# A change to a kernel

A Trainium2 kernel in raw Bass. Each change is traced through the code before it is run; then its result is given, and at the end why.

## The inputs

From the reference program:

~~~python
D_MODEL = 1024
BATCH = 1
SEQ = 512
DEPTH = 4
N_MIXERS = 3
EXPAND = 2
D_INNER = EXPAND * D_MODEL
POOL_WINDOWS = (2, 4, 8, 16)
N_POOL_GROUPS = len(POOL_WINDOWS)
POOL_GROUP = D_INNER // N_POOL_GROUPS
CONV_WIDTH = 3
N_HEADS = 16
QK_NOPE_DIM = 128
QK_ROPE_DIM = 64
V_HEAD_DIM = D_INNER // N_HEADS
Q_LORA_RANK = 384
KV_LORA_RANK = 256
MLA_IN_DIM = Q_LORA_RANK + KV_LORA_RANK + QK_ROPE_DIM + D_INNER
ATTN_SCALE = (QK_NOPE_DIM + QK_ROPE_DIM) ** -0.5
ROPE_BASE = 10000.0
Q_BLOCK = 128
NORM_EPS = 1e-6
MAX_POS_OFFSET = 1024
N_POOL = (DEPTH + 2) // 3
N_CONV = (DEPTH + 1) // 3
N_MLA = DEPTH // 3
DEPTH_2 = 2
CHUNK = 64
EPS = 1e-6
ROPE_THETA = 10000.0
SB_HEAD_DIM = 64
SB_WIDTH = D_MODEL // 2
SB_HEADS = SB_WIDTH // SB_HEAD_DIM
DF_HEAD_DIM = 64
DF_WIDTH = D_MODEL - SB_WIDTH
DF_HEADS = DF_WIDTH // (2 * DF_HEAD_DIM)
MIX_WIDTH = SB_WIDTH + DF_WIDTH
PROJ_WIDTH = 3 * SB_WIDTH + 3 * DF_WIDTH
D_FF = 4 * D_MODEL
_drawn_inputs = setup_inputs
def setup_inputs(seed=0):
    out = dict(first_inputs(seed))
    for name, value in second_inputs(seed + 1).items():
        if name != "x":
            out[name + "_2"] = value
    return out
def setup_inputs(seed=0):
    import zlib
    import numpy as np
    out = dict(_drawn_inputs(seed))
    spreads = {}
    factors = {'pool_scale': 3.173,
     'mla_norm': 8.0,
     'mla_q_norm': 8.0,
     'mla_kv_norm': 8.0,
     'attn_norm_2': 4.046,
     'subln_norm_2': 7.638,
     'lam_q2_2': 8.0,
     'mlp_norm_2': 3.677,
     'final_norm_2': 2.827}
    for name, (base, spread) in spreads.items():
        noise = np.random.default_rng([zlib.crc32(name.encode()), seed]).standard_normal(out[name].shape)
        drawn = base * np.exp(spread * noise) if base else spread * noise
        out[name] = __import__('jax').numpy.asarray(drawn.astype(out[name].dtype))
    for name, factor in factors.items():
        out[name] = (out[name] * factor).astype(out[name].dtype)
    return out
~~~

## The kernel

This version passes the check below. Parts that the changes do not touch are left out, as marked.

~~~python
import itertools
import math
from contextlib import ExitStack
import numpy as np
import concourse.bass as bass
from concourse import mybir
F32 = mybir.dt.float32
F32R = mybir.dt.float32r
I32 = mybir.dt.int32
ALU = mybir.AluOpType
ACT = mybir.ActivationFunctionType
AXX = mybir.AxisListType.X
S = 512
NT = 8
WN = 1024
NRAW = 4
NSPLIT = 3
LOOK = 2
# ... lines 19 to 38 left out
NVEC = _at
C_ID, C_ONE, C_CAUS, C_CHUNK, C_INV, C_CNT, C_SGN, C_EPS = (
    0, 128, 256, 384, 512, 513, 513 + 64, 513 + 65)
NCONST = 513 + 66
KOFF = (0, 512, 896, 1152)
# ... lines 44 to 57 left out
TURN_BANKS = (2, 3, 4, 5, 6, 7, 0, 1)
BACK_BANKS = (4, 5, 6, 7, 2, 3, 4, 5)
# ... lines 60 to 65 stand in the diff
WEIGHT_OF = {"Q1": "A11", "W5": "S1", "Q6": "S2", "Q2": "A12", "Q7": "S3", "Q3": "S4", "Q4": "A22"}
CHAIN_OF = {"Q1": "A", "W5": "C", "Q6": "A", "Q2": "B", "Q7": "A", "Q3": "C", "Q4": "A"}
CHAIN_BEFORE = {"Q6": "Q1", "Q7": "Q6", "Q4": "Q7", "Q3": "W5"}
CHAIN_LAST = ("Q2", "Q3", "Q4")
POST = {"Q1": (0, 0, 1), "W5": (1, 1, -1), "Q6": (0, 1, 1), "Q2": (0, 0, 1), "Q7": (1, 1, -1), "Q3": (0, 1, 1),
        "Q4": (1, 0, -1)}
# ... lines 72 to 78 stand in the diff
    def said(self, *a, **k):
        return self
# ... lines 81 to 85 left out
        self.do = handle
        self.sems = sems
        self.past = {}
    def wait_ge(self, name, value):
        if value > self.past.get(name, 0):
            self.past[name] = value
            self.do.wait_ge(self.sems[name], value)
class Counts:
# ... lines 94 to 98 left out
    def mark(self, name, *results, by=1):
        self.total[name] += by
        for r in results:
            assert r not in self.value or r[0] in ("accfree", "wfree", "stored"), r
            self.value[r] = (name, self.total[name])
        return self.sems[name], by
    def at(self, *result):
        if self.known is None:
# ... lines 107 to 115 stand in the diff
        flips.append((len(units), on))
    def out_units(name, w, rb, first=0):
# ... lines 118 to 127 left out
            if g % 2:
                out_units(f"po{j}", D[f"pool_out{j}"], g // 2)
# ... lines 130 to 138 stand in the diff
    add(("kr",), D["mla_lat"][:, 5120:5632], 512, True)
    for i in range(3):
# ... lines 141 to 182 left out
    for n, u in enumerate(units):
        on = False
        for at, now in flips:
# ... lines 186 to 194 stand in the diff
        i = next(count) % 4 if i is None else i
        table[key] = (i, last[i])
        last[i] = key
    def several(keys):
        for key in keys:
# ... lines 200 to 215 left out
    for i2 in range(8):
# ... lines 217 to 238 left out
        for key, i in (
                (("pj", l, "sq", 0), 0), (("pj", l, "sk", 0), 1), (("sw", l, "dq", 0), 2), (("t1", l, "dq", 0), 3),
                (("sw", l, "dk", 0), 0), (("t1", l, "dk", 0), 1), (("pj", l, "sq", 1), 2), (("sw", l, "dk", 1), 3),
                (("t1", l, "dk", 1), 0), (("pj", l, "sk", 1), 1), (("sw", l, "dk", 2), 2), (("sw", l, "dq", 1), 3),
                (("t1", l, "dk", 2), 1), (("t1", l, "dq", 1), 0), (("sw", l, "dq", 2), 2), (("rs", l, 0), 3),
                (("rt", "df", l, 0), 0), (("sw", l, "dq", 3), 1), (("t1", l, "dq", 2), 0), (("t1", l, "dq", 3), 3),
# ... lines 245 to 256 left out
def program(nc, D, out):
    ctx = ExitStack()
    with ctx:
        def sb(name, cols, dt=F32, parts=128):
            return ctx.enter_context(nc.sbuf_tensor(name, [parts, cols], dt))
        x = [sb(f"x{i}", S) for i in range(8)]
        XH = [sb(f"xh{i}", S, F32R) for i in range(8)]
        XL = [sb(f"xl{i}", S, F32R) for i in range(8)]
        YH = [sb(f"yh{i}", S, F32R) for i in range(8)]
        YL = [sb(f"yl{i}", S, F32R) for i in range(8)]
        g_at = nc.sbuf_base
        G = [sb(f"g{i}", S, F32R) for i in range(20)]
        sets_at = nc.sbuf_base
# ... lines 270 to 272 left out
        def over(name, cols, at, dt=F32):
            return nc.alloc_sbuf_tensor_at(name, [128, cols], dt, offset=at)
# ... lines 275 to 277 left out
        RB = {"A11": over("a11", 2048, g_at + 16384), "A12": over("a12", 2048, g_at + 24576),
              "A21": over("a21", 2048, sets_at + 20480), "A22": over("a22", 2048, sets_at + 28672),
# ... lines 280 to 286 stand in the diff
        R = sb("r", S)
        OB = sb("ob", S)
        ACC = sb("acc", S)
        COS = sb("cos", S)
        SIN = sb("sin", S)
        const = sb("const", NCONST)
        vec = sb("vec", NVEC)
        onesr = sb("onesr", 128, F32R)
        trir = sb("trir", 128, F32R)
        identr = sb("identr", 128, F32R)
        hidden = sb("hidden", 128, F32R)
# ... lines 298 to 304 stand in the diff
        ident = const[:, C_ID:C_ID + 128]
        ones = const[:, C_ONE:C_ONE + 128]
# ... lines 307 to 310 left out
        def vcol(name, i):
            return vec[:, VEC[name] + i:VEC[name] + i + 1]
        def sc(base, i, n=1):
            return small[:, base + i:base + i + n]
        def temp(*key):
            n = temps[key][0]
            return TF[n][:, PAD:PAD + S]
        def shifted(key, d):
            return TF[temps[key][0]][:, PAD - d:PAD + S - d]
        place = {}
        def ps(*key):
            return PS[place.get(key, 0)]
# ... lines 323 to 338 left out
        CD, CR2 = X1[:, 0:S], X1[:, S:2 * S]
# ... lines 340 to 342 left out
        CV = (S1[:, 0:S], S1[:, S:2 * S])
        CB = (S2[:, 0:S], S2[:, S:2 * S])
        R1 = SETS[1][0][:, 0:S]
        LAM, GS = small[:, 60:61], small[:, 61:62]
        def linit(l):
            return 0.8 - 0.6 * math.exp(-0.3 * l)
        def sum_parts(use):
# ... lines 350 to 355 stand in the diff
            return raw[slots[n][0]], ("raw", n)
        def zblock(half, tb):
# ... lines 358 to 364 left out
        def pe_program(handle, c):
# ... lines 366 to 369 left out
            def use(i, key):
                if ring[1][i] is not None:
                    pe.wait_ge(*at("psfree", *ring[1][i]))
# ... lines 373 to 375 left out
            def bank(*key):
                i = ring[0].pop(0)
                ring[0].append(i)
                return use(i, key)
            def unit_ready(n):
                pe.wait_ge(*at("wlo", n))
                return WH[n % NSPLIT], WL[n % NSPLIT]
            def mm3(o, lh, ll, rh_, rl_, start, stop):
                pe.do.matmul(o, lh, rh_, start=start, stop=False)
                pe.do.matmul(o, lh, rl_, start=False, stop=False)
                return pe.do.matmul(o, ll, rh_, start=False, stop=stop)
            def mm3_on(o, lh, ll, rh_, rl_, stop):
                pe.do.matmul(o, lh, rh_, start=False, stop=False, skip_group_check=True)
                pe.do.matmul(o, lh, rl_, start=False, stop=False, skip_group_check=True)
                return pe.do.matmul(o, ll, rh_, start=False, stop=stop, skip_group_check=True)
            def gemm8(key, h, l, ready=None, norm=None):
                n = unit[key]
                wh, wl = unit_ready(n)
# ... lines 394 to 404 left out
            def out_proj(name, rb, first=0):
                for m in range(first, 8):
                    gemm8((name, rb, m), YH, YL, (lambda k: ("yl", name, rb, k)) if m == first else None)
# ... lines 408 to 473 left out
            def pool_layer(j, st):
                for g in range(4):
# ... lines 476 to 482 left out
                    for i2 in range(2):
                        n = unit["grp", j, g, i2]
                        wh, wl = unit_ready(n)
                        for ii in range(2):
                            b = bank("grp", j, g, 2 * i2 + ii)
                            for k in range(4):
# ... lines 489 to 491 left out
                                gh, gl = G[(g % 2) * 8 + k], G[(g % 2) * 8 + 4 + k]
                                mm = mm3(b[:, :], wh[:, cc], wl[:, cc], gh[:, :], gl[:, :], k == 0, k == 3)
# ... lines 494 to 502 stand in the diff
                        xgemm(1, "cz", i)
                    if i2 % 4 == 3:
                        out_proj("co", i2 // 4)
            def turn_probs(src, key):
                for kbs, k0, n in TP:
# ... lines 508 to 514 left out
                    mm.then_inc(*mark("group", ("mm", "tp") + key + (kbs[0],)))
# ... lines 516 to 521 left out
            def mla_layer():
                def q_up(key, n, cols):
                    wh, wl = unit_ready(n)
# ... lines 525 to 529 left out
                def k_up(h, n, c0):
                    wh, wl = unit_ready(n)
# ... lines 532 to 983 left out
        def own_temp(e, at, *key):
            before = temps[key][1]
            if before is not None:
                e.wait_ge(*at("tfree", *before))
            return temp(*key)
        QUARTERS = ((0, 32), (32, 0), (64, 96), (96, 64))
        def act_program(handle, c):
# ... lines 991 to 1010 left out
            def taking(*key):
                weights(unit[key] + LOOK)
            def high(dst, src, need, done, scale=None):
                act.wait_ge(*at(*need))
                if scale is None:
                    act.do.activation(dst, src, ACT.Copy).then_inc(*mark("act", done))
                else:
                    act.do.activation(dst, src, ACT.Copy, scale=scale).then_inc(*mark("act", done))
# ... lines 1019 to 1067 left out
            def out_proj(name, rb, done=None, first=0):
                for m in range(first, 8):
                    taking(name, rb, m)
                    if done:
                        done(m)
            def y_high(name, rb, k, src, need, rows=slice(0, 128), done=None):
                if rb:
                    act.wait_ge(*at("mm", name, rb - 1, 7))
                high(YH[k][rows, :], src, need, done or ("yh", name, rb, k))
            def pool_layer(j, st, done):
                for g in range(4):
                    for i in range(4):
# ... lines 1080 to 1085 left out
                        if g > 1:
                            act.wait_ge(*at("mm", "grp", j, g - 2, 3))
                        pooled = temp("B2" if g % 2 == 0 else "B1", j, g, i)
                        high(G[(g % 2) * 8 + i][:, :], pooled, ("pooled", j, g, i), ("gh", j, g, i))
                    for i in range(4):
                        weights(unit["z", j, g, i] + 3)
                        act.wait_ge(*at("zr", j, g, i))
                        act.do.activation(PZ[i], PZ[i], ACT.Silu).then_inc(*mark("act", ("zs", j, g, i)))
# ... lines 1094 to 1099 left out
            def sines():
                for dst, nm in ((SIN, "sin"), (COS, "cos")):
# ... lines 1102 to 1128 stand in the diff
                key = (l, name, k) if name else (l, k)
                for qd, o in QUARTERS:
                    a = act.do.activation(sw[qd:qd + 32, :], src[o:o + 32, :], ACT.Copy)
                a.then_inc(*mark("act", ("sw",) + key))
            def turn_high(dst, key, need, before=None):
                if before:
                    act.wait_ge(*at(*before))
# ... lines 1136 to 1291 left out
                        act.do.activation(R[:, :], ps("rb")[:, :], ACT.Copy).then_inc(
                            *mark("act", ("rstd", 6), ("psfree", "rb")))
# ... lines 1294 to 1313 left out
                    swap(l, nm, h, ps(nm, l, h), ("mm", nm, l, h))
# ... lines 1315 to 1547 left out
                def t_high(q, k):
                    high(TT[k][:, 0:1024], TS[:, :], ("tsum", q, k), ("tth", q, k))
# ... lines 1550 to 1630 left out
        def dve_program(handle, c):
# ... lines 1632 to 1634 left out
            def mine():
                return "dve", c.total["dve"]
            def weights(n):
                while made[0] <= min(n, len(units) - 1):
                    k = made[0]
                    made[0] += 1
                    _, ncol, dup, on_pool = units[k]
# ... lines 1642 to 1655 left out
            def taking(*key):
                weights(unit[key] + LOOK)
            def low(dst, src, h, need, *done):
                dve.wait_ge(*at(*need))
                dve.do.tensor_tensor(dst, src, f(h), ALU.subtract).then_inc(*mark("dve", *done))
# ... lines 1661 to 1663 left out
            def recip_root(use, dst):
# ... lines 1665 to 1667 left out
                dve.wait_ge(*at("root", use))
                dve.do.reciprocal(dst, temp(*rt_key(use))).then_inc(
# ... lines 1670 to 1673 left out
            def scaled(dst, st, key, *done):
                dve.wait_ge(*at("mm", *key))
                dve.wait_ge(*at("rstd", st))
                dve.do.tensor_tensor(dst, ps(*key)[:, :], R[:, :], ALU.mult).then_inc(
                    *mark("dve", ("psfree",) + key, *done))
            def x_low(st, m):
                low_scaled(XL[m][:, :], x[m][:, :], XH[m][:, :], vcol(NORMS[st], m), ("xh", st, m), ("xl", st, m))
            def add_out(m, key, *done):
# ... lines 1682 to 1691 stand in the diff
                        low_scaled(XL[m][:, :], x[m][:, :], XH[m][:, :], vcol("attn_norm0", m), ("xh", 4, m),
                                   ("xl", 4, m))
            def load():
                weights(0)
                dve.wait_ge(*at("vec"))
# ... lines 1697 to 1701 left out
                dve.wait_ge(*at("const"))
# ... lines 1703 to 1705 left out
                dve.do.tensor_scalar(hidden[:, :], m_before, 1.0, -NEG, ALU.subtract, ALU.mult).then_inc(
                    *mark("dve", ("ones",)))
            def pool_layer(j, st, out_st):
                sc_name = f"pool_scale{j}"
                for g in range(4):
                    w = 2 ** (g + 1)
                    for i in range(4):
# ... lines 1713 to 1722 left out
                        for d in range(g + 1):
                            dst = (names[d % 2],) + key
# ... lines 1725 to 1747 left out
                    for i2 in range(2):
                        taking("grp", j, g, i2)
                        for i in (2 * i2, 2 * i2 + 1):
                            key = (j, g, i)
                            t = own_temp(dve, at, "gy", *key)
                            dve.wait_ge(*at("mm", "grp", *key))
                            dve.wait_ge(*at("zs", *key))
                            dve.do.scalar_tensor_tensor(t, ps("grp", *key)[:, :], vcol(sc_name, 4 * g + i), PZ[i],
                                                        ALU.mult, ALU.mult).then_inc(
                                *mark("dve", ("gy",) + key, ("psfree", "grp") + key))
                            yi = (g % 2) * 4 + i
                            low(YL[yi][:, :], t, YH[yi][:, :], ("yh", f"po{j}", g // 2, yi),
                                ("yl", f"po{j}", g // 2, yi), ("tfree", "gy") + key)
# ... lines 1761 to 1773 stand in the diff
                            *mark("dve", ("psfree", "cc", i)))
                        taking("ch", i)
                        t = own_temp(dve, at, "ch", i)
                        dve.wait_ge(*at("mm", "ch", i))
# ... lines 1778 to 1791 stand in the diff
                            dve.wait_ge(*at("czy", i - 2))
                        dve.do.tensor_tensor(CB[i % 2], ps("cb", i)[:, :], CV[i % 2], ALU.mult).then_inc(
                            *mark("dve", ("cb", i), ("psfree", "cb", i)))
# ... lines 1795 to 1810 stand in the diff
                    dve.wait_ge(*at(*n))
                dve.do.tensor_tensor(t1, src, COS[:, :], ALU.mult).then_inc(*mark("dve", ("ta",) + key, *done))
# ... lines 1813 to 1830 left out
            def positions():
                dve.wait_ge(*at("pos"))
                dve.do.tensor_copy(OB[:, :], POS.bitcast(I32)).then_inc(*mark("dve"))
                dve.wait_ge(*mine())
                dve.do.tensor_scalar(OB[:, :], OB[:, :], const[:, C_INV:C_INV + 1], None, ALU.mult).then_inc(*mark("dve"))
            def angle(nm, r, turn, back):
                dve.wait_ge(*mine())
                dve.do.tensor_scalar(TURNS, OB[:, :], 1.0 / TWO_PI, turn, ALU.mult, ALU.add).then_inc(*mark("dve"))
                dve.wait_ge(*mine())
                dve.do.tensor_scalar(TURNS, TURNS, MAGIC, None, ALU.add).then_inc(*mark("dve"))
                dve.wait_ge(*mine())
                dve.do.tensor_scalar(TURNS, TURNS, MAGIC, None, ALU.subtract).then_inc(*mark("dve"))
                for src, step in ((OB[:, :], C1), (r, C2), (r, C3)):
                    dve.wait_ge(*mine())
                    dve.do.scalar_tensor_tensor(r, TURNS, -step, src, ALU.mult, ALU.add).then_inc(*mark("dve"))
                if back:
                    dve.wait_ge(*mine())
                    dve.do.tensor_scalar(r, r, back, None, ALU.add).then_inc(*mark("dve"))
                dve.wait_ge(*mine())
                dve.do.tensor_scalar(r, r, PI_LO, -PI_LO, ALU.min, ALU.max).then_inc(*mark("dve", ("angle", nm)))
# ... lines 1851 to 1904 left out
                def gate(h):
                    scaled(Z3[h % 3], 2, ("mz", h), ("mz", h))
# ... lines 1907 to 2086 left out
                        dve.do.tensor_tensor(SA[:, k0:k0 + n], SL[:, k0:k0 + n], ps("sb", l, h, kbs[0])[:, 0:n],
                                             ALU.subtract).then_inc(
                            *mark("dve", ("logw", l, h, kbs[0]), ("psfree", "sb", l, h, kbs[0])))
# ... lines 2090 to 2312 left out
                def t_low(q, k):
                    low(TT[k][:, 1024:2048], TS[:, :], TT[k][:, 0:1024], ("tth", q, k), ("ttl", q, k))
# ... lines 2315 to 2429 left out
        def pool_program(handle, c):
# ... lines 2431 to 2433 left out
            def mine():
                return "pool", c.total["pool"]
# ... lines 2436 to 2456 left out
            def taking(*key):
                weights(unit[key] + LOOK)
# ... lines 2459 to 2468 left out
            def turn(key, *done):
                sw, t1 = temp("sw", *key), temp("t1", *key)
# ... lines 2471 to 2475 left out
            def out_proj(name, rb, st=None, first=0):
                for m in range(first, 8):
                    taking(name, rb, m)
                    if st is not None and m:
                        add_square(st, m)
                        if st == 4:
                            pool.wait_ge(*at("sq2", m))
                            pool.wait_ge(*at("obsq", m - 1))
                            pool.do.tensor_tensor(OB[:, :], OB[:, :], temp("sq2", m), ALU.add).then_inc(
                                *mark("pool", ("obsq", m), ("tfree", "sq2", m)))
            def pool_layer(j, st):
                for g in range(4):
                    for i in range(4):
                        taking("u", j, g, i)
                    for i in range(4):
                        taking("z", j, g, i)
# ... lines 2492 to 2514 stand in the diff
                        pool.wait_ge(*at("rec", "m", h, base))
                        for i, qb in enumerate(qbs):
# ... lines 2517 to 2649 left out
            second_layer(1)
        def sp_program(handle, c):
            sp = Engine(handle, sems)
# ... lines 2653 to 2667 stand in the diff
                    if q % 4:
                        sp.wait_ge(*at("wlo", unit["zq", q - 1, "W5", kk]))
                        sp.wait_ge(*at("wsrc", q - 1, "S2", kk))
                    else:
                        sp.wait_ge(*at("mm", "pv", q // 4, "d", 3))
                    sp.do.dma_start(RB["S1"][:, kk * 1024:kk * 1024 + 1024], D["ff2t"][q, 1, 0, kk]).then_inc(
                        *mark(f"ff2base{kk}", ("wbase", q, kk), by=16))
                    for name, half, rows in PIECES:
                        if q % 4:
                            if name in ("A11", "A12"):
                                sp.wait_ge(*at("wsrc", q - 1, "S4", kk))
                            sp.wait_ge(*at("wlo", unit["zq", q - 1, {"A11": "Q6", "A12": "Q3", "A21": "Q7",
                                                                     "A22": "Q4"}[name], kk]))
                        else:
                            sp.wait_ge(*at("mm", "ss", q // 4, 7, 0))
                            sp.wait_ge(*at("mm", "pv", q // 4, "d", 3))
                        sp.do.dma_start(RB[name][:, kk * 1024:kk * 1024 + 1024], D["ff2t"][q, half, rows, kk]).then_inc(
# ... lines 2685 to 2830 left out
    lam = np.stack([np.concatenate([i["lam_q1_2"][l], i["lam_k1_2"][l], i["lam_q2_2"][l], i["lam_k2_2"][l]])
                    for l in range(2)])
# ... lines 2833 to 2841 left out
    arrays, D = {}, {}
# ... lines 2843 to 2845 left out
        D[name] = nc.dram_tensor(f"in_{name}", a.shape, _mybir.dt.from_np(a.dtype), kind="ExternalInput").ap()
# ... lines 2847 to 2850 left out
~~~

## The check

Each version is built for the chip and then run in the instruction-level simulator with its race detector on. The run must end, and the outputs must be finite and agree with the reference within bounds. A version can fail by a data race, a semaphore race, a deadlock, NaN or inf, wrong values, a read of memory that it has not written, or a refusal by the build. The simulator fills memory that was never written with NaN and refuses most reads of bytes that still belong to an earlier tile. The race detector takes semaphore waits and drains, with what follows from them, as order. Queue order serves between TensorE's matmuls and transposes, except in the row-tile case below; on another engine it does not order a compute instruction's write after an earlier compute instruction's read, whatever the distance. It also counts as data races, when nothing orders them, two engines on one PSUM bank and 32-partition quadrant, reads included; two matmuls from different row tiles of one tiling mode into one bank and quadrant; and two Pool instructions in which different Q7 cores both read or both write the same 16 partitions, the cores being counted from each operand's start partition. A wait on an engine's compute instruction covers its earlier compute instructions. Most reads of SBUF or PSUM bytes last written under another tensor's name are refused, padding included.

## Change 1, to the kernel above

~~~diff
--- before.py
+++ after.py
@@ -60,6 +60,9 @@
 SUMS_SPLIT = (1, 2, 3, 5, 7)
 NORM_AT = 5
 LAST_ROWS = (1, 0, 4, 2, 3, 5, 7, 6)
+CONV_BLOCKS = (2, 3, 4, 5, 6, 8, 9, 10, 11, 12, 13, 14)
+CONV_PAIRS = ((16, 32), (0, 48))
+CONV_PARTS = (("Q1", "Q2"), ("Q6", "W5"), ("Q7", "Q3"), ("Q4",))
 FF_ORDER = (0, 4, 1, 5, 2, 6, 3, 7)
 PRODUCTS = ("Q1", "Q2", "Q6", "W5", "Q7", "Q3", "Q4")
 PIECES = (("A11", 0, 0), ("A21", 1, 0), ("A12", 0, 1), ("A22", 1, 1))
@@ -72,7 +75,7 @@
 POST_BEFORE = {"Q2": "Q1", "Q7": "W5", "Q3": "Q6"}
 ROWS_Y = {"Q1": (0, 0), "Q2": (4, 0), "Q3": (4, 256)}
 ROWS_T = {"W5": 0, "Q6": 1, "Q7": 2, "Q4": 3}
-SEMS = ("xin0", "xin1", "xin2", "xin3", "xin4", "xin5", "xin6", "xin7", "consts", "vec", "raw0", "raw1", "raw2", "raw3", "pos", "lam", "cos", "sin", "fn", "out",
+SEMS = ("xin0", "xin1", "xin2", "xin3", "xin4", "xin5", "xin6", "xin7", "consts", "vec", "raw0", "raw1", "raw2", "raw3", "raw4", "raw5", "pos", "lam", "cos", "sin", "fn", "out",
         "ff2A110", "ff2A111", "ff2A120", "ff2A121", "ff2A210", "ff2A211", "ff2A220", "ff2A221",
         "ff2base0", "ff2base1", "ff2S10", "ff2S11", "ff2S30", "ff2S31", "group", "whi", "wlo", "wlop", "act", "dve", "pool")
 class Quiet:
@@ -107,9 +110,11 @@
             return "act", 0
         return self.known[result]
 def unit_table(D):
-    units, index, lows = [], {}, False
-    def add(key, src, ncol, dup=False):
+    units, index, loads, wide, narrow = [], {}, [], [], []
+    def add(key, src, ncol, dup=False, load=True):
         index[key] = len(units)
+        if load and not isinstance(src, tuple):
+            loads.append(len(units))
         units.append([src, ncol, dup])
     flips = []
     def low(on):
@@ -130,9 +135,21 @@
     pool_units(0)
     for i2 in range(8):
         for i in (2 * i2, 2 * i2 + 1):
+            if i in CONV_BLOCKS:
+                for j in range(4):
+                    for p, (first, second) in enumerate(CONV_PAIRS):
+                        part = (D["conv_in"][0, first + i], ("S", i, p, 0), ("S", i, p, 1),
+                                D["conv_in"][0, second + i])[j]
+                        add(("cp", i, p, j), part, 512 if j == 3 else 1024, load=j == 0)
+                if i == CONV_BLOCKS[1]:
+                    wide.append(len(loads))
+                loads.extend(index["cp", i, p, j] for p, j in ((0, 0), (1, 0), (0, 3), (1, 3)) if j == 3)
+                continue
             for off, nm in ((16, "cc"), (32, "ch"), (0, "cb"), (48, "cz")):
                 add((nm, i), D["conv_in"][0, off + i], 1024)
         if i2 % 4 == 3:
+            if i2 == 7:
+                narrow.append(len(loads))
             out_units("co", D["conv_out"], i2 // 4)
     for i in (3, 4):
         add(("lat", i), D["mla_lat"][:, i * 1024:(i + 1) * 1024], 1024)
@@ -186,9 +203,17 @@
             if at + (0 if now else 0) <= max(n - LOOK, 0):
                 on = now
         u.append(on)
-    loaded = [n for n, u in enumerate(units) if not isinstance(u[0], tuple)]
-    slots = {n: (i % NRAW, loaded[i - NRAW] if i >= NRAW else None) for i, n in enumerate(loaded)}
-    return units, index, slots
+    queue, holder, slots = list(range(NRAW)), {}, {}
+    for i, n in enumerate(loads):
+        if i in wide:
+            queue = [NRAW, NRAW + 1] + queue
+        if i in narrow:
+            queue = [q for q in queue if q < NRAW]
+        q = queue.pop(0)
+        queue.append(q)
+        slots[n] = q, holder.get(q)
+        holder[q] = n
+    return units, index, slots, loads
 def temp_table():
     table, last, count = {}, [None] * 4, itertools.count()
     def add(key, i=None):
@@ -280,7 +305,10 @@
               "S1": over("wsum1", 2048, g_at + 32768)}
         RB["S2"], RB["S3"], RB["S4"] = RB["A11"], RB["A21"], RB["A12"]
         TS = over("tsum", 1024, sets_at + 36864)
-        raw = [sb(f"raw{i}", WN) for i in range(NRAW)]
+        TC = [over(f"tc{k}", 2048, g_at + 8192 * k, F32R) for k in range(4)]
+        SW = [over("sw0", 2048, g_at + 32768), over("sw1", 2048, sets_at + 30720)]
+        RX = [over(f"rx{k}", 1024, sets_at + 10240 + 4096 * k) for k in range(2)]
+        raw = [sb(f"raw{i}", WN) for i in range(NRAW)] + RX
         WH = [sb(f"wh{i}", WN, F32R) for i in range(NSPLIT)]
         WL = [sb(f"wl{i}", WN, F32R) for i in range(NSPLIT)]
         TF = [sb(f"t{i}", S + PAD) for i in range(4)]
@@ -298,7 +326,9 @@
         small = sb("small", 64)
         PS = [ctx.enter_context(nc.psum_tensor(f"ps{i}", [128, S], F32)) for i in range(8)]
         sems = {n: ctx.enter_context(nc.semaphore(f"s_{n}")) for n in SEMS}
-        units, unit, slots = unit_table(D)
+        units, unit, slots, loads = unit_table(D)
+        conv_first = {unit["cp", i, p, 0]: (i, p) for i in CONV_BLOCKS for p in range(2)}
+        conv_last = {unit["cp", i, p, 3] for i in CONV_BLOCKS for p in range(2)}
         temps = temp_table()
         def f(ap):
             return ap.bitcast(F32)
@@ -350,6 +380,11 @@
             return (PTH[:, 0:S], PTL[:, 0:S]) if use in (2, 5, 7) else (DFH[:, 0:S], DFL[:, 0:S])
         def weight_source(n):
             src, ncol = units[n][0:2]
+            if n in conv_last:
+                return raw[slots[n][0]][:, 512:1024], ("raw", n)
+            if isinstance(src, tuple) and src[0] == "S":
+                _, i, p, half = src
+                return SW[p][:, half * 1024:half * 1024 + 1024], ("ws", i, p, half)
             if isinstance(src, tuple):
                 q, name, kk = src
                 return RB[WEIGHT_OF[name]][:, kk * 1024:kk * 1024 + 1024], ("wsrc", q, WEIGHT_OF[name], kk)
@@ -494,9 +529,49 @@
                             mm.then_inc(*mark("group", ("mm", "grp", j, g, 2 * i2 + ii), ("wfree", n)))
                     if g % 2:
                         out_proj(f"po{j}", g // 2)
+            def conv_part(i, p, j):
+                n = unit["cp", i, p, j]
+                wh, wl = unit_ready(n)
+                if j == 0:
+                    bank("cA", i, p)
+                    bank("cB", i, p)
+                for c, name in enumerate(CONV_PARTS[j]):
+                    chain = CHAIN_OF[name]
+                    o = ps("cA", i, p)[:, 0:256] if chain == "A" else ps("cB", i, p)[:, 256 * "BC".index(chain):
+                                                                                  256 * "BC".index(chain) + 256]
+                    if name == "Q6":
+                        pe.wait_ge(*at("ca1", i, p))
+                    if name == "Q7":
+                        pe.wait_ge(*at("ca2", i, p))
+                    if name == "Q3":
+                        pe.wait_ge(*at("cc1", i, p))
+                    if name == "Q4":
+                        pe.wait_ge(*at("ca3", i, p))
+                    for k in range(4):
+                        cc = slice(c * 512 + k * 128, c * 512 + k * 128 + 128)
+                        if name in ROWS_Y:
+                            y0, c0 = ROWS_Y[name]
+                            xh, xl = XH[y0 + k][:, c0:c0 + 256], XL[y0 + k][:, c0:c0 + 256]
+                        else:
+                            c0 = ROWS_T[name] * 256
+                            pe.wait_ge(*at("tcl", k))
+                            xh, xl = TC[k][:, c0:c0 + 256], TC[k][:, 1024 + c0:1024 + c0 + 256]
+                        if name in CHAIN_BEFORE:
+                            mm = mm3_on(o, wh[:, cc], wl[:, cc], xh, xl, k == 3)
+                        else:
+                            mm = mm3(o, wh[:, cc], wl[:, cc], xh, xl, k == 0, k == 3)
+                    done = [("mm", "c", i, p, name)]
+                    if name == CONV_PARTS[j][-1]:
+                        done.append(("wfree", n))
+                    mm.then_inc(*mark("group", *done))
             def conv_layer():
                 for i2 in range(8):
                     for i in (2 * i2, 2 * i2 + 1):
+                        if i in CONV_BLOCKS:
+                            for j in range(4):
+                                for p in range(2):
+                                    conv_part(i, p, j)
+                            continue
                         xgemm(1, "cc", i, first=i == 0)
                         xgemm(1, "ch", i, norm=1 if i == 0 else None)
                         xgemm(1, "cb", i)
@@ -1102,27 +1177,102 @@
                     act.wait_ge(*at("angle", nm))
                     act.do.activation(dst[:, :], dst[:, :], ACT.Sin).then_inc(*mark("act", (nm,)))
             def conv_layer(done):
+                def tap(i):
+                    act.wait_ge(*at("ch", i))
+                    if i > 1:
+                        act.wait_ge(*at("cb", i - 2))
+                    act.do.activation(CV[i % 2], temp("ch", i), ACT.Copy, scale=vcol("conv_w2", i)).then_inc(
+                        *mark("act", ("cv2", i)))
+                def gate(i):
+                    t = temp("cz", i)
+                    act.wait_ge(*at("czr", i))
+                    act.do.activation(t, t, ACT.Silu).then_inc(*mark("act", ("czs", i)))
+                def y_out(i):
+                    y_high("co", i // 8, i % 8, temp("cz", i), ("czy", i))
+                def x_scaled(k):
+                    if k:
+                        act.wait_ge(*at("tcs", k - 1))
+                    for dst, m in ((COS, k), (SIN, k + 4)):
+                        act.wait_ge(*at("x", 1, m))
+                        a = act.do.activation(dst[:, :], x[m][:, :], ACT.Copy, scale=vcol("conv_norm", m))
+                    a.then_inc(*mark("act", ("xg", k)))
+                def t_high(k):
+                    if k == 0:
+                        act.wait_ge(*at("mm", "grp", 0, 3, 3))
+                    high(TC[k][:, 0:1024], RX[k % 2][:, :], ("tcs", k), ("tch", k))
+                def first_sum(i, p):
+                    o = CB[i % 2] if p else CD
+                    if p and i > 1:
+                        act.wait_ge(*at("czy", i - 2))
+                    if not p:
+                        act.wait_ge(*at("ch", i - 1))
+                    act.wait_ge(*at("mm", "c", i, p, "Q1"))
+                    act.do.activation(o[:, 0:256], ps("cA", i, p)[:, 0:256], ACT.Copy).then_inc(
+                        *mark("act", ("ca1", i, p)))
+                def second_sums(i, p):
+                    o = CB[i % 2] if p else CD
+                    act.wait_ge(*at("mm", "c", i, p, "Q6"))
+                    act.do.activation(o[:, 256:512], ps("cA", i, p)[:, 0:256], ACT.Copy).then_inc(
+                        *mark("act", ("ca2", i, p)))
+                    t = own_temp(act, at, "cz" if p else "ch", i)
+                    act.wait_ge(*at("mm", "c", i, p, "W5"))
+                    act.do.activation(t[:, 256:512], ps("cB", i, p)[:, 256:512], ACT.Copy).then_inc(
+                        *mark("act", ("cc1", i, p)))
+                def seven(i):
+                    late = i - 1 in CONV_BLOCKS
+                    for s in range(8):
+                        if s == 1:
+                            first_sum(i, 0)
+                        if s == 2:
+                            first_sum(i, 1)
+                        if s in (3, 4):
+                            second_sums(i, s - 3)
+                        if late and s == 0:
+                            tap(i - 1)
+                        if late and s == 1:
+                            gate(i - 1)
+                        weights(unit["cp", i, s % 2, s // 2] + LOOK)
+                        if late and s == 4:
+                            y_out(i - 1)
+                def eight(i):
+                    late = i - 1 in CONV_BLOCKS
+                    taking("cc", i)
+                    if i == 0:
+                        root(1, 1024)
+                    if late:
+                        tap(i - 1)
+                        gate(i - 1)
+                    if i == 1:
+                        t_high(1)
+                        x_scaled(2)
+                    taking("ch", i)
+                    if late:
+                        y_out(i - 1)
+                    tap(i)
+                    if i == 1:
+                        t_high(2)
+                        x_scaled(3)
+                    taking("cb", i)
+                    if i == 0:
+                        x_scaled(0)
+                    if i == 1:
+                        t_high(3)
+                    taking("cz", i)
+                    if i == 0:
+                        t_high(0)
+                        x_scaled(1)
+                    gate(i)
+                    y_out(i)
                 for i2 in range(8):
                     for i in (2 * i2, 2 * i2 + 1):
-                        taking("cc", i)
-                        if i == 0:
-                            root(1, 1024)
-                        taking("ch", i)
-                        act.wait_ge(*at("ch", i))
-                        if i > 1:
-                            act.wait_ge(*at("cb", i - 2))
-                        act.do.activation(CV[i % 2], temp("ch", i), ACT.Copy, scale=vcol("conv_w2", i)).then_inc(
-                            *mark("act", ("cv2", i)))
-                        taking("cb", i)
-                        taking("cz", i)
-                        t = temp("cz", i)
-                        act.wait_ge(*at("czr", i))
-                        act.do.activation(t, t, ACT.Silu).then_inc(*mark("act", ("czs", i)))
-                        y_high("co", i // 8, i % 8, t, ("czy", i))
-                        if i == 5:
-                            sines()
+                        if i in CONV_BLOCKS:
+                            seven(i)
+                        else:
+                            eight(i)
                     if i2 % 4 == 3:
                         out_proj("co", i2 // 4, done if i2 == 7 else None)
+                    if i2 == 3:
+                        sines()
             def swap(l, name, k, src, need, psum=None):
                 sw = own_temp(act, at, "sw", l, name, k) if name else own_temp(act, at, "sw", l, k)
                 act.wait_ge(*at(*need))
@@ -1682,10 +1832,12 @@
                 dve.wait_ge(*at("mm", *key))
                 dve.do.tensor_tensor(x[m][:, :], ps(*key)[:, :], x[m][:, :], ALU.add).then_inc(
                     *mark("dve", ("psfree",) + key, *done))
-            def out_proj(name, rb, st=None, first=0):
+            def out_proj(name, rb, st=None, first=0, between={}):
                 for m in range(first, 8):
                     taking(name, rb, m)
                     add_out(m, (name, rb, m), ("x", name, rb, m) if st is None else ("x", st, m))
+                    if m in between:
+                        between[m]()
                     if st is not None and st != "mid" and st < 8:
                         x_low(st, m)
                     if st == "mid":
@@ -1761,13 +1913,91 @@
                     if g % 2:
                         out_proj(f"po{j}", g // 2, out_st if g == 3 else None)
             def conv_layer():
+                def taps(i):
+                    a = CV[i % 2]
+                    dve.wait_ge(*at("cv2", i))
+                    dve.do.scalar_tensor_tensor(a, shifted(("ch", i), 1), vcol("conv_w1", i), a, ALU.mult,
+                                                ALU.add).then_inc(*mark("dve"))
+                    dve.wait_ge(*mine())
+                    dve.do.scalar_tensor_tensor(a, shifted(("ch", i), 2), vcol("conv_w0", i), a, ALU.mult,
+                                                ALU.add).then_inc(*mark("dve", ("cv0", i), ("tfree", "ch", i)))
+                def y_out(i):
+                    low(YL[i % 8][:, :], temp("cz", i), YH[i % 8][:, :], ("yh", "co", i // 8, i % 8),
+                        ("yl", "co", i // 8, i % 8), ("tfree", "cz", i))
+                def t_low(k):
+                    low(TC[k][:, 1024:2048], RX[k % 2][:, :], TC[k][:, 0:1024], ("tch", k), ("tcl", k))
+                def third_sum(i, p):
+                    t = temp("cz" if p else "ch", i)
+                    dve.wait_ge(*at("mm", "c", i, p, "Q7"))
+                    dve.wait_ge(*at("cc1", i, p))
+                    dve.do.tensor_tensor(t[:, 256:512], ps("cA", i, p)[:, 0:256], t[:, 256:512], ALU.add).then_inc(
+                        *mark("dve", ("ca3", i, p)))
+                def upper(i, p):
+                    o = CB[i % 2] if p else CD
+                    dve.wait_ge(*at("mm", "c", i, p, "Q3"))
+                    dve.wait_ge(*at("ca2", i, p))
+                    dve.do.tensor_tensor(o, ps("cB", i, p)[:, :], o, ALU.add).then_inc(
+                        *mark("dve", ("cup", i, p), ("psfree", "cB", i, p)))
+                def both_scaled(i):
+                    dve.wait_ge(*at("cup", i, 0))
+                    dve.do.tensor_tensor(CD, CD, CR2, ALU.mult).then_inc(*mark("dve", ("cd", i)))
+                def lower(i, p, half):
+                    t, by = temp("cz" if p else "ch", i), R if p else CD
+                    cc = slice(256 * half, 256 * half + 256)
+                    if not p:
+                        dve.wait_ge(*at("cd", i))
+                    if half:
+                        dve.wait_ge(*at("ca3", i, p))
+                        dve.do.scalar_tensor_tensor(t[:, cc], t[:, cc], -1.0, by[:, cc], ALU.mult, ALU.mult).then_inc(
+                            *mark("dve", ("clow", i, p)))
+                    else:
+                        dve.wait_ge(*at("mm", "c", i, p, "Q4"))
+                        dve.do.scalar_tensor_tensor(t[:, cc], ps("cA", i, p)[:, 0:256], -1.0, by[:, cc], ALU.mult,
+                                                    ALU.mult).then_inc(
+                            *mark("dve", ("czr" if p else "ch", i), ("psfree", "cA", i, p)))
+                def gated(i):
+                    o = CB[i % 2]
+                    dve.wait_ge(*at("cup", i, 1))
+                    dve.wait_ge(*at("cv", i))
+                    dve.do.tensor_tensor(o, o, CV[i % 2], ALU.mult).then_inc(*mark("dve", ("cb", i)))
+                def seven(i):
+                    late = i - 1 in CONV_BLOCKS
+                    for s in range(8):
+                        if late and s == 0:
+                            lower(i - 1, 1, 1)
+                            lower(i - 1, 1, 0)
+                        if late and s == 1:
+                            taps(i - 1)
+                        if late and s == 2:
+                            gated(i - 1)
+                        if s == 5:
+                            third_sum(i, 0)
+                            upper(i, 0)
+                            both_scaled(i)
+                        if s == 6:
+                            third_sum(i, 1)
+                            lower(i, 0, 1)
+                        if s == 7:
+                            lower(i, 0, 0)
+                            upper(i, 1)
+                        weights(unit["cp", i, s % 2, s // 2] + LOOK)
+                        if late and s == 4:
+                            y_out(i - 1)
                 for i2 in range(8):
                     for i in (2 * i2, 2 * i2 + 1):
+                        if i in CONV_BLOCKS:
+                            seven(i)
+                            continue
+                        late = i - 1 in CONV_BLOCKS
                         taking("cc", i)
                         if i == 0:
                             recip_root(1, R[:, :])
                             dve.wait_ge(*mine())
                             dve.do.tensor_tensor(CR2, R[:, :], R[:, :], ALU.mult).then_inc(*mark("dve", ("r2",)))
+                        if late:
+                            lower(i - 1, 1, 1)
+                            lower(i - 1, 1, 0)
+                            taps(i - 1)
                         dve.wait_ge(*at("mm", "cc", i))
                         dve.wait_ge(*at("r2"))
                         dve.do.tensor_tensor(CD, ps("cc", i)[:, :], CR2, ALU.mult).then_inc(
@@ -1778,14 +2008,16 @@
                         dve.wait_ge(*at("psfree", "cc", i))
                         dve.do.tensor_tensor(t, ps("ch", i)[:, :], CD, ALU.mult).then_inc(
                             *mark("dve", ("ch", i), ("psfree", "ch", i)))
-                        a = CV[i % 2]
-                        dve.wait_ge(*at("cv2", i))
-                        dve.do.scalar_tensor_tensor(a, shifted(("ch", i), 1), vcol("conv_w1", i), a, ALU.mult,
-                                                    ALU.add).then_inc(*mark("dve"))
-                        dve.wait_ge(*mine())
-                        dve.do.scalar_tensor_tensor(a, shifted(("ch", i), 2), vcol("conv_w0", i), a, ALU.mult,
-                                                    ALU.add).then_inc(*mark("dve", ("cv0", i), ("tfree", "ch", i)))
+                        if late:
+                            gated(i - 1)
+                        taps(i)
+                        if i == 1:
+                            t_low(1)
+                        if late:
+                            y_out(i - 1)
                         taking("cb", i)
+                        if i == 1:
+                            t_low(2)
                         dve.wait_ge(*at("mm", "cb", i))
                         dve.wait_ge(*at("cv", i))
                         if i > 1:
@@ -1795,16 +2027,16 @@
                         taking("cz", i)
                         t = own_temp(dve, at, "cz", i)
                         scaled(t, 1, ("cz", i), ("czr", i))
-                        low(YL[i % 8][:, :], t, YH[i % 8][:, :], ("yh", "co", i // 8, i % 8),
-                            ("yl", "co", i // 8, i % 8), ("tfree", "cz", i))
+                        if i == 0:
+                            t_low(0)
                         if i == 1:
-                            positions()
-                        if i == 2:
-                            angle("sin", SIN[:, :], 0.0, 0.0)
-                        if i == 3:
-                            angle("cos", COS[:, :], 0.25, math.pi / 2)
-                    if i2 % 4 == 3:
-                        out_proj("co", i2 // 4, 2 if i2 == 7 else None)
+                            t_low(3)
+                        y_out(i)
+                    if i2 == 3:
+                        out_proj("co", 0, between={1: positions, 2: lambda: angle("sin", SIN[:, :], 0.0, 0.0),
+                                                   4: lambda: angle("cos", COS[:, :], 0.25, math.pi / 2)})
+                    if i2 == 7:
+                        out_proj("co", 1, 2)
             def turn_cos(key, src, need, *done):
                 t1 = own_temp(dve, at, "t1", *key)
                 for n in need:
@@ -2492,23 +2724,67 @@
                     if g % 2:
                         out_proj(f"po{j}", g // 2, st if g == 3 else None)
             def conv_layer():
-                for i2 in range(8):
-                    for i in (2 * i2, 2 * i2 + 1):
-                        taking("ch", i)
-                        pool.wait_ge(*at("cv0", i))
-                        pool.wait_ge(*at("rstd", 1))
-                        pool.do.tensor_tensor(CV[i % 2], CV[i % 2], R[:, :], ALU.mult).then_inc(*mark("pool", ("cv", i)))
-                        taking("cz", i)
-                        t = temp("cz", i)
-                        pool.wait_ge(*at("czs", i))
-                        pool.wait_ge(*at("cb", i))
-                        pool.do.tensor_tensor(t, t, CB[i % 2], ALU.mult).then_inc(*mark("pool", ("czy", i)))
-                        if i == 6:
-                            pool.wait_ge(*at("sin"))
-                            pool.do.tensor_scalar(SIN[:, :], SIN[:, :], const[:, C_SGN:C_SGN + 1], None,
-                                                  ALU.mult).then_inc(*mark("pool", ("sinr",)))
-                    if i2 % 4 == 3:
-                        out_proj("co", i2 // 4, 2 if i2 == 7 else None)
+                def taps(i):
+                    pool.wait_ge(*at("cv0", i))
+                    pool.wait_ge(*at("rstd", 1))
+                    pool.do.tensor_tensor(CV[i % 2], CV[i % 2], R[:, :], ALU.mult).then_inc(*mark("pool", ("cv", i)))
+                def gated(i):
+                    t = temp("cz", i)
+                    pool.wait_ge(*at("czs", i))
+                    pool.wait_ge(*at("cb", i))
+                    pool.do.tensor_tensor(t, t, CB[i % 2], ALU.mult).then_inc(*mark("pool", ("czy", i)))
+                def t_sums(k):
+                    y, y4, t = COS, SIN, RX[k % 2]
+                    t1, t2, t3, t4 = [t[:, 256 * n:256 * n + 256] for n in range(4)]
+                    pool.wait_ge(*at("xg", k))
+                    if k > 1:
+                        pool.wait_ge(*at("tcl", k - 2))
+                    pool.do.tensor_tensor(t1, y[:, 0:256], y[:, 256:512], ALU.subtract).then_inc(
+                        *mark("pool", ("tc1", k)))
+                    pool.do.tensor_tensor(t3, y4[:, 256:512], y[:, 256:512], ALU.subtract)
+                    pool.wait_ge(*at("tc1", k))
+                    pool.do.tensor_tensor(t2, t1, y4[:, 256:512], ALU.add).then_inc(*mark("pool", ("tc2", k)))
+                    pool.wait_ge(*at("tc2", k))
+                    pool.do.tensor_tensor(t4, t2, y4[:, 0:256], ALU.subtract).then_inc(*mark("pool", ("tcs", k)))
+                def w_sums(i, p):
+                    first, last = unit["cp", i, p, 0], unit["cp", i, p, 3]
+                    a, b = raw[slots[first][0]], raw[slots[last][0]]
+                    s2, s1, s3, s4 = [SW[p][:, 512 * n:512 * n + 512] for n in range(4)]
+                    pool.wait_ge(*at("raw", last))
+                    before = max((m for m in CONV_BLOCKS if m < i), default=None)
+                    if before is not None:
+                        pool.wait_ge(*at("wlo", unit["cp", before, p, 1]))
+                    pool.do.tensor_tensor(s1, b[:, 0:512], b[:, 512:1024], ALU.add).then_inc(
+                        *mark("pool", ("ws1", i, p)))
+                    pool.wait_ge(*at("raw", first))
+                    if before is not None:
+                        pool.wait_ge(*at("wlo", unit["cp", before, p, 2]))
+                    pool.do.tensor_tensor(s3, a[:, 0:512], b[:, 0:512], ALU.add)
+                    pool.wait_ge(*at("ws1", i, p))
+                    pool.do.tensor_tensor(s2, s1, a[:, 0:512], ALU.add).then_inc(*mark("pool", ("ws", i, p, 0)))
+                    pool.wait_ge(*at("ws", i, p, 0))
+                    pool.do.tensor_tensor(s4, s2, a[:, 512:1024], ALU.add).then_inc(*mark("pool", ("ws", i, p, 1)))
+                for i in range(16):
+                    if i - 1 in CONV_BLOCKS:
+                        taps(i - 1)
+                        gated(i - 1)
+                    if i not in CONV_BLOCKS:
+                        taps(i)
+                    if i < 2:
+                        t_sums(2 * i)
+                    if i not in CONV_BLOCKS:
+                        gated(i)
+                    if i < 2:
+                        t_sums(2 * i + 1)
+                    if i + 1 in CONV_BLOCKS:
+                        for p in range(2):
+                            w_sums(i + 1, p)
+                    if i == 7:
+                        out_proj("co", 0)
+                        pool.wait_ge(*at("sin"))
+                        pool.do.tensor_scalar(SIN[:, :], SIN[:, :], const[:, C_SGN:C_SGN + 1], None,
+                                              ALU.mult).then_inc(*mark("pool", ("sinr",)))
+                out_proj("co", 1, 2)
             def mla_layer():
                 def probs(h):
                     for base, qbs in MLA_SETS:
@@ -2653,15 +2929,15 @@
             mark, at = c.mark, c.at
             made = [0]
             def weights(n):
-                while made[0] <= min(n, len(units) - 1):
-                    k = made[0]
+                while made[0] < len(loads) and (loads[made[0]] <= n or loads[made[0]] in conv_last):
+                    k = loads[made[0]]
                     made[0] += 1
-                    src, ncol, _, _ = units[k]
-                    if isinstance(src, tuple):
-                        continue
+                    src, ncol = units[k][0], 1024 if k in conv_last else units[k][1]
                     slot, before = slots[k]
                     if before is not None:
                         sp.wait_ge(*at("wlo", before))
+                    if before in conv_first:
+                        sp.wait_ge(*at("ws", *conv_first[before], 1))
                     sp.do.dma_start(raw[slot][:, 0:ncol], src).then_inc(*mark(f"raw{slot}", ("raw", k), by=16))
             def pieces(q):
                 for kk in range(2):
~~~

### Trace

Step 1. The hunks in order.
- Constants: CONV_BLOCKS (12 blocks in seven-product form), CONV_PAIRS, CONV_PARTS.
- SEMS gains raw4 and raw5.
- unit_table: an explicit `loads` list, `wide`/`narrow` marks, and cp units of 1024 columns, the last of each pair 512.
- Slots: a queue of 4, 6 after wide, 4 again after narrow.
- Buffers: TC at g_at + 8192k, SW at g_at+32768 and sets_at+30720, RX at sets_at+10240 and +14336; `raw` becomes 4 + RX.
- conv_first and conv_last; weight_source for SW and for raw halves.
- PE: conv_part with banks cA and cB.
- Act: x_scaled, t_high, sum copies, and eight/seven; sines moved to after co 0.
- DVE: out_proj gets `between`; taps, t_low, the sums; positions and angles moved.
- Pool: taps, gated, t_sums, w_sums in a flat loop; its conv `taking` calls are gone.
- SP: loads walk `loads`, with an extra `ws` wait.

Step 2. Slots. NRAW is 4. Blocks 0 and 1 load eight units, so block 1 holds slots 0 to 3 in some rotation a, b, c, d. Block 2 loads (2,0,0)a, (2,1,0)b, (2,0,3)c, (2,1,3)d. Block 3 loads (3,0,0)a and (3,1,0)b, then the wide mark is met and (3,0,3) takes 4 and (3,1,3) takes 5. Reuse of a conv_first slot waits for `wlo` and for `ws(...,1)`, Pool's last reading sum. Reuse of a conv_last slot waits only for its `wlo`. Is Pool's read of b covered? Act splits units in order, so unit j=3 is split after j=2, whose source needs `ws(i,p,1)`. That closes the raw reads.

Step 3. PE products. Q1 into cA[0:256], Q2 into cB[0:256], Q6 onto cA after `ca1`, W5 into cB[256:512], Q7 onto cA after `ca2`, Q3 onto cB[256:512] after `cc1`, Q4 onto cA after `ca3`. Does W5's start matmul damage Q2's sum in the same bank? The Trainium skill's PSUM page says first_mm clears bits over the whole bank and leaves the data. Q2 is finished by then, and Q3 adds only onto columns 256:512, whose bits W5 sets. The values hold. Act's reads of cA are followed by PE writes only after their waits, and DVE's read of Q7 is followed by Q4 after `ca3`. PE next writes cB, after Act's copy, at Q3 behind `cc1`. No bank conflict shows here.

Step 4. The transformed input T, trip i = 0, across Act and Pool.
Act's eight(0): tap(0); x_scaled(0) after taking cb; then t_high(0), x_scaled(1), gate(0), y_out(0).
Pool's i = 0: taps(0), t_sums(0), gated(0), t_sums(1).
t_high(0) waits `tcs(0)`, and t_sums(0) comes before gated(0), so it needs only `xg(0)` and `cv0(0)`. x_scaled(1) waits `tcs(0)`, already given. gate(0) marks `czs(0)`, gated(0) runs and marks `czy(0)`, and y_out(0) follows. t_sums(1) then waits `xg(1)`, marked before gate(0). This trip progresses, provided DVE reaches `czr(0)`: its scaled call stands before `t_low(0)`, so it does.

Step 5. Trip i = 1, with the same two queues.
Act's eight(1): `t_high(1)`, which needs `tcs(1)`, issued after gated(0): fine. Then x_scaled(2) waits `tcs(1)`. tap(1) waits `ch(1)` from DVE. `t_high(2)` waits `tcs(2)`.
Pool's i = 1: taps(1) needs `cv0(1)`, which DVE gives after Act's tap(1); then t_sums(2) needs `xg(2)` and `tcl(0)`, both earlier. So `tcs(2)` arrives and x_scaled(3) marks `xg(3)`.
Next in Act, after `taking("cb", i)`, stands:
`if i == 1: t_high(3)`, and only after it `taking("cz", i)` and `gate(i)`.
t_high(3) is `high(..., ("tcs", k), ...)`, whose first line is `act.wait_ge(*at(*need))`, so Act waits for `tcs(3)`.
`tcs(3)` is marked in t_sums(3), which Pool reaches by `if i < 2: t_sums(2 * i + 1)`, after `if i not in CONV_BLOCKS: gated(i)`. Block 1 is not in CONV_BLOCKS, so gated(1) does run first.
gated(1) opens with `pool.wait_ge(*at("czs", i))`. `czs(1)` is marked only by Act's gate(1).

Step 6. Can anything break this circle? Act at t_high(3) needs Pool's t_sums(3); Pool before t_sums(3) needs Act's gate(1); gate(1) is behind t_high(3) in Act's one instruction stream. The wait is on semaphore "act" at the count recorded for `czs(1)`. High's own increment for `tch(3)` lies between the present count and that one, so the threshold cannot be met earlier. Semaphore "act" is incremented through Act's marks, and `tcs(3)` sits on "pool" above everything issued before gated(1). Does Engine.past skip either wait? It skips only values already waited for; `czs(1)` is later than any act value Pool has waited for (`xg(3)` is not yet reached), and `tcs(3)` is above `tcs(2)`. Both waits are really emitted. Engines take their streams in order, so neither passes its own wait.

Step 7. Is late == True anywhere that would move gate(1)? `late = i - 1 in CONV_BLOCKS` with i = 1 asks for 0, which is false. The plain `gate(i)` is the only one, after t_high(3). The circle stands for every schedule.

Step 8. Remaining places. RX[1] becomes raw5. SP's first load into it, (3,1,3), has `before` None, and the preceding SP waits are `wlo(2,1,0)` and `ws(2,1,1)`. DVE makes `wlo(2,1,0)` inside taking("cz", 1), as unit cz1 + 2, ahead of `t_low(3)`, which reads RX[1]. Pool's w_sums(2) waits for no `tcl(3)`. That read looks unordered with the DMA. It would be met only later: `wlo(2,1,0)` needs Act's high half, made in taking("cz", 1), behind the blocked t_high(3). So SP never issues that DMA.

Step 9. Pool pairs in t_sums: t1 and t3 are separate ranges, t2 waits `tc1`, t4 waits `tc2`, and t3 is covered by the later Pool mark. In w_sums the order is the same. The aliases of RX and SW over SETS rest on left-out lines and are not judged.

Step 10. Weighing. The cycle Act t_high(3) → Pool t_sums(3) → Pool gated(1) → Act gate(1) is closed by printed lines alone and comes before the suspected race on RX[1], which needs progress beyond it. The forecast is a run that stops in block 1 of the conv layer, with Act and Pool waiting on each other, and PE, DVE and SP starving behind them.

Verdict before the run: it deadlocks (chance of passing: 3 in 100).

### Result

The version deadlocked.

~~~text
DeadlockException: Deadlock detected!
simulate(): machine quiescent with 15 timeline(s) still parked — deadlock:
  Core 0: ACT waits for PL, PL waits for ACT.
  Core 0: ACT is stuck at I-2775 (Activation, kernel.py:1091): s_pool (Sem142) is 27 and must be >= 31. PL I-1122 (TensorTensor, kernel.py:2735) would add 1, but comes 1 instruction after I-1121, where PL is stuck; 217 more instructions would add to it.
  Core 0: PL is s
~~~

## Trying a fix

Steps 5 and 6 found it: ACT's s_pool wait, 27 against 31, is t_high(3) awaiting tcs(3); PL's stop at I-1121 is gated(1). gate(1) must precede t_high(3). Step 8's RX[1] race then becomes reachable, so SP must wait for tcl.

~~~diff
--- before.py
+++ after.py
@@ -1256,6 +1256,4 @@
                     if i == 0:
                         x_scaled(0)
-                    if i == 1:
-                        t_high(3)
                     taking("cz", i)
                     if i == 0:
@@ -1263,4 +1261,6 @@
                         x_scaled(1)
                     gate(i)
+                    if i == 1:
+                        t_high(3)
                     y_out(i)
                 for i2 in range(8):
@@ -2937,4 +2937,6 @@
                     if before is not None:
                         sp.wait_ge(*at("wlo", before))
+                    elif slot >= NRAW:
+                        sp.wait_ge(*at("tcl", slot - NRAW + 2))
                     if before in conv_first:
                         sp.wait_ge(*at("ws", *conv_first[before], 1))
~~~

gate(1) needs only czr(1), which DVE gives before t_low(3); Pool then passes gated(1) and t_sums(3). SP's new waits follow every load that DVE needs up to tcl(3), so no new circle appears. What the deadlock may hide weighs heavily: the printed signs of Q6 do not cancel in the products unless a left-out line negates it, and the aliases over SETS and the moved positions rest on left-out lines. Chance of passing: 50 in 100.

The patched version gave wrong values.

~~~text
output 0 (1, 512, 1024): relative error 1.261e+00 (under 2e-2 is asked for); farthest at (0, 59, 400): 8.127416610717773 for -9.812100410461426
~~~

### A second try, on top of the first

The first fault is gone: the run ends without deadlock or race, and one that it hid shows. The message gives relative error 1.261, farthest at (0, 59, 400). In conv_part let S = s1 = b1 + b2. For columns 256:512, `upper` sums Q1 + Q6 + W5 + Q3. Its y11 terms are a1, S + a1 from s2 times t2, and S from s1 times t1: 2*a1 + 2*S where 0 is needed. With Q6 negated they cancel, and so do the stray terms of both lower halves. Change 1 introduced t_sums with t2 of the wrong sign, while t4 = t2 - y21 has the right one. The repair must negate t2 only after t4 has read it. Doing so in t_sums mends every block; in w_sums it would recur per block.

~~~diff
--- before.py
+++ after.py
@@ -2746,5 +2746,7 @@
                     pool.do.tensor_tensor(t2, t1, y4[:, 256:512], ALU.add).then_inc(*mark("pool", ("tc2", k)))
                     pool.wait_ge(*at("tc2", k))
-                    pool.do.tensor_tensor(t4, t2, y4[:, 0:256], ALU.subtract).then_inc(*mark("pool", ("tcs", k)))
+                    pool.do.tensor_tensor(t4, t2, y4[:, 0:256], ALU.subtract).then_inc(*mark("pool", ("tc3", k)))
+                    pool.wait_ge(*at("tc3", k))
+                    pool.do.tensor_scalar(t2, t2, -1.0, None, ALU.mult).then_inc(*mark("pool", ("tcs", k)))
                 def w_sums(i, p):
                     first, last = unit["cp", i, p, 0], unit["cp", i, p, 3]
~~~

With t2 negated, upper gives a1*y12 + a2*y22 and the lower halves give -b1 and -b2 terms, which the factor -1.0 turns right. The wait on tc3 orders t4's read before the overwrite, and tcs now marks the last write, so Act and the next x_scaled stay covered. One more Pool count per k adds no circle. A second value fault in left-out aliases or in the moved angles is the remaining risk. Chance of passing: 82 in 100.

The patched version passed the check.

The last run confirms that negating `t2` restores the values, with the first try's edits in place; the patched version was not run on a chip. The patch cures the two reported faults and keeps the seven-product form. `t_high(3)` now follows `gate(1)`, and SP's first RX loads wait for `tcl`. By the printed lines, issuing `t_sums(3)` before `gated(1)` on Pool would also open the circle, so moving `gate(1)` was not the only way. Negating s2 in `w_sums`, after s4 has read it, would also mend the signs. Negating s2 was not run. No run tested the `tcl` hunk alone.

## Why change 1 failed

The rule that decides the first fault comes from the code: each wait sits in an in-order stream ahead of the work that would release the other. Before the change, the printed waits ahead of each block's Silu, marked `czs`, asked of Pool's work on that block at most `cv`, by way of DVE's `czr`. Pool marks `cv` before it waits for `czs`, and Act's wait for `czy` came after the Silu.

The second fault is one of algebra. Products summed into one output block must have signs under which the unwanted block terms cancel, and neither a semaphore wait nor PSUM's accumulation checks that. The former four full products per block had no such terms.

A chip would hang too, since neither threshold can be reached; the Trainium skill's page on debugging hangs lists unsatisfiable semaphore waits as a cause.

The trace in hindsight. The forecast was right. Steps 5 and 6 decided it, and they hold. Step 3's "The values hold" is true of the PSUM bits and says too much as a statement about values: no step checked the signs of the seven products, and the run after the first try gave wrong values once the cycle was gone. Step 8's second fault, the DMA into RX[1] unordered with `t_low(3)`, was never reached in the failing version. The patched version makes SP wait for `tcl(2)` and `tcl(3)` before the first loads into RX, so no run shows that fault by itself. Step 8's timing of `wlo(2,1,0)` and step 2's order of Act's splits rest partly on left-out `weights` lines. Step 9 leaves the SETS aliases open; the patched version passed with them as they stand.

To carry over. When a change adds a cross-engine pipeline to existing per-block work, write both engines' wait order for the first blocks and wherever that order changes, and check that no wait stands ahead of a mark on which its own release depends, directly or through other engines. When it also replaces plain products by combined sums, expand each output block and check that the unwanted terms cancel and that the wanted ones keep the right sign.
